# A change to a kernel

A Trainium2 kernel in Tile for eight cores. Each change is traced through the code before it is run; then its result is given, and at the end why.

## The inputs

From the reference program:

~~~python
D_MODEL = 1024
BATCH = 1
SEQ = 1024
DEPTH = 1
N_META = 16
BLOCK = 128
HEAD_DIM = 64
ROPE_THETA = 10000.0
EPS = 1e-6
NEG_INF = -1e30
SA_HEADS = 8
SA_KV_HEADS = 1
TOPK_MAX = 256
IDX_HEADS = 4
IDX_DIM = 64
SW_HEADS = 8
SW_KV_HEADS = 2
WINDOW = 128
D_FF = 2816
IN_SIZES = (
    SA_HEADS * HEAD_DIM,
    SA_KV_HEADS * HEAD_DIM,
    SA_KV_HEADS * HEAD_DIM,
    IDX_HEADS * IDX_DIM,
    IDX_DIM,
    IDX_HEADS,
    SW_HEADS * HEAD_DIM,
    SW_KV_HEADS * HEAD_DIM,
    SW_KV_HEADS * HEAD_DIM,
    D_MODEL,
    D_MODEL,
)
IN_WIDTH = int(sum(IN_SIZES))
IN_SPLITS = tuple(int(v) for v in np.cumsum(IN_SIZES)[:-1])
kernel_name = "hybrid_dsa_swa_sink_macaron_meta"
_drawn_inputs = setup_float32
def setup_float32(seed: int = 0) -> dict:
    key = jax.random.key(0)
    ks = jax.random.split(key, 20)
    f32 = jnp.float32
    nrm = lambda k, shape, fan_in: jax.random.normal(k, shape, f32) * (fan_in ** -0.5)
    gain = lambda k, shape: 1.0 + 0.01 * jax.random.normal(k, shape, f32)
    L = DEPTH
    return {
        "x": jax.random.normal(ks[0], (BATCH, SEQ, D_MODEL), f32),
        "meta_tokens": jax.random.normal(ks[1], (N_META, D_MODEL), f32),
        "norm_ffn1": gain(ks[2], (L, D_MODEL)),
        "w_ffn1_gate": nrm(ks[3], (L, D_MODEL, D_FF), D_MODEL),
        "w_ffn1_up": nrm(ks[4], (L, D_MODEL, D_FF), D_MODEL),
        "w_ffn1_down": nrm(ks[5], (L, D_FF, D_MODEL), D_FF),
        "norm_mix": gain(ks[6], (L, D_MODEL)),
        "w_in": nrm(ks[7], (L, D_MODEL, IN_WIDTH), D_MODEL),
        "sinks": 0.5 * jax.random.normal(ks[8], (L, SW_HEADS), f32),
        "w_branch_sparse": nrm(ks[9], (L, SA_HEADS * HEAD_DIM, D_MODEL), SA_HEADS * HEAD_DIM),
        "w_branch_swa": nrm(ks[10], (L, SW_HEADS * HEAD_DIM, D_MODEL), SW_HEADS * HEAD_DIM),
        "w_out": nrm(ks[11], (L, D_MODEL, D_MODEL), D_MODEL),
        "norm_ffn2": gain(ks[12], (L, D_MODEL)),
        "w_ffn2_gate": nrm(ks[13], (L, D_MODEL, D_FF), D_MODEL),
        "w_ffn2_up": nrm(ks[14], (L, D_MODEL, D_FF), D_MODEL),
        "w_ffn2_down": nrm(ks[15], (L, D_FF, D_MODEL), D_FF),
        "norm_final": gain(ks[16], (D_MODEL,)),
    }
def setup_float32(seed=0):
    import zlib
    import numpy as np
    out = dict(_drawn_inputs(seed))
    spreads = {}
    factors = {'norm_ffn1': 8.0, 'norm_mix': 8.0, 'sinks': 8.0, 'norm_ffn2': 8.0, 'norm_final': 5.712}
    for name, (base, spread) in spreads.items():
        noise = np.random.default_rng([zlib.crc32(name.encode()), seed]).standard_normal(out[name].shape)
        drawn = base * np.exp(spread * noise) if base else spread * noise
        out[name] = __import__('jax').numpy.asarray(drawn.astype(out[name].dtype))
    for name, factor in factors.items():
        out[name] = (out[name] * factor).astype(out[name].dtype)
    return out
def setup_inputs():
    return {k: jnp.asarray(v).astype(jnp.bfloat16) for k, v in setup_float32(0).items()}
~~~

## The kernel

This version passes the check below. Parts that the changes do not touch are left out, as marked.

~~~python
import ml_dtypes
import numpy as np
from concourse import mybir
import concourse.bass as bass
from concourse.kernels.custom_comms.operand import DstId, remote_transfer
from concourse.libnrt import PhysicalAddress, get_dma_mask_from_physical, logical_to_physical_core_id
BF = mybir.dt.bfloat16
F16 = mybir.dt.float16
F32 = mybir.dt.float32
AF = mybir.ActivationFunctionType
OP = mybir.AluOpType
AX = mybir.AxisListType
NK = 1040
DFF = 2816
ASC = 1.0 / 16.0
TINY = 1e-30
NTER = 8
NH = 11
def input_shard_spec():
    return {
        "w_ffn1_gate": (None, None, "hbm"),
        "w_ffn1_up": (None, None, "hbm"),
        "w_ffn1_down": (None, "hbm", None),
    }
# ... lines 25 to 55 left out
def kernel(tc, ins, outs):
# ... lines 57 to 59 left out
        def __init__(self, engine):
            self.engine = engine
        def __getattr__(self, name):
            call = getattr(self.engine, name)
            def run(*args, **kw):
                return tc.keep_in_program_order(call(*args, **kw))
            return run
    V, A, G, PE, SP = (InOrder(e) for e in (nc.vector, nc.scalar, nc.gpsimd, nc.tensor, nc.sync))
    GROUPS = [list(range(8))]
    tab_np, kpos_np, swm_np, rt_np = _tables()
    NT = tab_np.shape[-1]
# ... lines 71 to 85 left out
    BIG = {"act1", "swp", "gates", "mb"}
    with bigp as bigp, pool as pool, tpool as tpool, t4 as t4, t2 as t2, wpool as wpool, pp as pp, pp2 as pp2:
        def bank(shape, dt=F32, name="bk"):
            return pp.tile(shape, dt, name=name, tag="bk")
        def bank2(dt=F32, name="bk2"):
            return pp2.tile([128, 2, 512 if dt == F32 else 1024], dt, name=name, tag="bk2")
        def wtile(shape, name):
            return wpool.tile(shape, BF, name=name, tag="w")
        def C(shape, dt, name):
            if name in T4:
                return t4.tile(shape, dt, name=name, tag="t4")
            if name in BIG:
                return bigp.tile(shape, dt, name=name, tag="bg")
            if name in T2:
                return t2.tile(shape, dt, name=name, tag="t2")
            return pool.tile(shape, dt, name=name)
# ... lines 102 to 121 left out
        def w_cols(src, c0, n, name):
            t = wtile([128, 8, 256], name)
            SP.dma_start(out=t[:, :, 0:n], in_=src[:, c0 : c0 + n].rearrange("(k p) c -> p k c", p=128))
            return t
        def w_rows(src, r0, name, nb=2):
            t = wtile([128, 2, 1024], name)
            SP.dma_start(out=t[:, 0:nb, :], in_=src[r0 : r0 + 128 * nb, :].rearrange("(b p) c -> p b c", p=128))
            return t
# ... lines 130 to 136 left out
        def late_consts():
            SP.dma_start(out=tabs[:], in_=t_tab[bass.ds(pid * 130, 128), :])
            SP.dma_start(out=kpos[:], in_=t_kpos[:, :].broadcast_to([128, NK]))
            SP.dma_start(out=tabT[:].rearrange("p a f -> p (a f)"), in_=t_rt[bass.ds(pid * 128, 128), :])
            SP.dma_start(out=swm[:], in_=t_swm[bass.ds(pid * 128, 128), :])
            SP.dma_start(out=sink8[:], in_=ins["sinks"][:, :].broadcast_to([128, 8]))
            SP.dma_start(out=gfin[:], in_=ins["norm_final"][:].unsqueeze(0).broadcast_to([128, 1024]))
            G.tensor_copy(id32[:], idbf[:])
# ... lines 145 to 152 left out
        def heat(n, src, w=128):
            ps = bank([128, w], name="heat")
            for i in range(n):
                PE.matmul(ps[:], lhsT=ones_bf[:], rhs=src[:, 0:w], start=True, stop=True)
        tick = C([128, 32], BF, "tick")
        ticks = []
        def mark(src):
            i = len(ticks)
            ticks.append(i)
            V.tensor_copy(tick[:, i : i + 1], src)
        def heat_marked(n):
            i = len(ticks) - 1
            ps = bank([128, 512], name="heat")
            for _ in range(n):
                PE.matmul(ps[:], lhsT=ones_bf[:], rhs=tick[:, i : i + 1].broadcast_to([128, 512]), start=True, stop=True)
        def heat_wide(n):
            ps = bank([128, 512], name="heat")
            for _ in range(n):
                PE.matmul(ps[:].rearrange("p (a b) -> p a b", a=4), lhsT=ones_bf[:], rhs=idbf[:].unsqueeze(1).broadcast_to([128, 4, 128]), start=True, stop=True)
# ... lines 172 to 184 left out
        def rsq(n, P):
            A.activation(sss[n][:], sss[n][:], AF.Abs_reciprocal_sqrt, scale=1.0 / 1024.0, bias=eps[0:P, :])
# ... lines 187 to 221 left out
        CH = [(256 * c, 2) for c in range(5)] + [(1280, 1)]
        cb, cb2 = C([128, NK], F32, "cb"), C([128, NK], F32, "cb2")
        for ci, (c0, nb) in enumerate(CH):
            g_t = w_cols(ins["w_ffn1_gate"][0], c0, 128 * nb, f"f1g{ci}")
            u_t = w_cols(ins["w_ffn1_up"][0], c0, 128 * nb, f"f1u{ci}")
            for b in range(nb):
# ... lines 228 to 231 left out
                sg = tpool.tile([128, 260], F32, name="sg")
# ... lines 233 to 245 left out
        def w_in_cols(c0, name, n=256, after=None):
            wt = wtile([128, 8, 256], name)
            if after is not None:
                G.tensor_copy(wt[0:1, 0, 0:1], after)
            SP.dma_start(out=wt[:, :, 0:n], in_=wi_[:, c0 : c0 + n].rearrange("(k p) c -> p k c", p=128))
            return wt
        wk = wtile([128, 8, 256], "wk")
        for c0, at, n in ((512, 0, 64), (896, 64, 68), (576, 132, 64)):
# ... lines 254 to 263 left out
        def down1(ps, d, c0):
            for f in range(NH):
                PE.matmul(ps, lhsT=wd1[f // 2][:, f % 2, 128 * d : 128 * d + 128], rhs=act1[:, f, c0 : c0 + 130], start=(f == 0), stop=(f == NH - 1))
# ... lines 267 to 316 left out
        def own_down(t):
            own[t] = ps = bank2()
            for i in range(2):
                down1(ps[:, i, 0:130], 2 * t + i, 0)
        own_down(0)
        own_down(1)
        def add_peer(hf):
            s_ = slice(4 * hf, 4 * hf + 4)
            V.scalar_tensor_tensor(hx[:, s_, 0:128], recv[:, s_, 2:130], 0.5 / ASC, xT[:, s_, 0:128], OP.mult, OP.add)
            V.scalar_tensor_tensor(hx[:, s_, 128:130], recv[:, s_, 0:2], 0.5 / ASC, xT[:, s_, 128:130], OP.mult, OP.add)
# ... lines 327 to 330 left out
        def fin1(t):
            V.scalar_tensor_tensor(h1[:, 2 * t : 2 * t + 2, :], own[t][:, :, 0:130], 0.5 / ASC, hx[:, 2 * t : 2 * t + 2, :], OP.mult, OP.add)
            if t < 2:
                own_down(t + 2)
            if t == 1:
                add_peer(1)
        u2 = norm_T(h1, 1, 130, "u2", fin1, lambda: heat(10, idbf))
        A.activation(warm[:], eps[:], AF.Tanh)
        def rope_apply(E, src, tab, H, tag):
            t1 = tpool.tile([128, H, 64], F32, name="rt1_" + tag, tag="rt1", bufs=1)
            t2_ = tpool.tile([128, H, 64], F32, name="rt2_" + tag, tag="rt2", bufs=1)
            E.tensor_tensor(t1[:], src, tab[:, 0:64].unsqueeze(1).broadcast_to([128, H, 64]), OP.mult)
            E.tensor_tensor(t2_[:, :, 0:32], src[:, :, 32:64], tab[:, 64:96].unsqueeze(1).broadcast_to([128, H, 32]), OP.mult)
            E.tensor_tensor(t2_[:, :, 32:64], src[:, :, 0:32], tab[:, 96:128].unsqueeze(1).broadcast_to([128, H, 32]), OP.mult)
            return t1, t2_
# ... lines 346 to 348 left out
        def kproj(ps, c0, c1, rhs):
            for k in range(8):
                PE.matmul(ps, lhsT=u2[:, k, c0:c1], rhs=rhs(k), start=(k == 0), stop=(k == 7))
        def keys_mm(s_):
            held = []
            for wt, at in (((wk, w2)[s_], 0), (wks, 128 * s_)):
                ps = bank([128, 130])
                for k in range(8):
                    PE.matmul(ps[:], lhsT=wt[:, k, at : at + 128], rhs=u2[:, k, :], start=(k == 0), stop=(k == 7))
                held.append(ps)
            return held
        def keys_rope(s_, held):
            kt = [tpool.tile([128, 130], F32, name=f"kt{i}", tag=f"kt{i}", bufs=1) for i in range(2)]
            for i in range(2):
                V.tensor_tensor(kt[i][:], held[i][:], tabT[:, i, :], OP.mult)
            V.tensor_tensor(kown[s_][:], kt[0][:], kt[1][:], OP.add)
        def vals_mm(c0, c1):
            ps = bank([128, 196])
            kproj(ps[0 : c1 - c0, 0:68], c0, c1, lambda k: wk[:, k, 128:196])
            kproj(ps[0 : c1 - c0, 68:196], c0, c1, lambda k: w2[:, k, 128:256])
            return ps
# ... lines 370 to 387 left out
        KT = [C([128, 8, 130], F16, f"KT{s_}") for s_ in range(2)]
        VT = C([128, 8, 192], F16, "VT")
        VM = C([16, 192], F16, "VM")
# ... lines 391 to 398 left out
        def by_block(s_, p0, p1):
            return KT[s_][p0:p1, :, 0:128].rearrange("p c (b i) -> p b c i", b=8)
        def by_meta(s_, p0, p1):
            return KT[s_][p0:p1, :, 128:130]
        def order(E, dst, p0, p1, s_):
            E.tensor_copy(dst[p0:p1, 16:NK].rearrange("p (b c i) -> p b c i", b=8, c=8), by_block(s_, p0, p1))
            E.tensor_copy(dst[p0:p1, 0:16].rearrange("p (c i) -> p c i", c=8), by_meta(s_, p0, p1))
# ... lines 406 to 415 left out
        held = {}
        def q_proj(i, ws, t):
            if t == 0:
                held["q", i] = bank([128, 512])
            kproj(held["q", i][:, 256 * t : 256 * t + 256], 0, 128, lambda k: ws[t][:, k, :])
        S = C([128, NK], F32, "S")
# ... lines 422 to 426 left out
        for h in range(4):
            rel = t4.tile([128, 1024], F32, name="rel", tag="t4")
# ... lines 429 to 461 left out
        def q_rope(i):
            src = qsb[:, i, :].rearrange("p (h d) -> p h d", h=8)
            t1, t2_ = rope_apply(G, src, tab8, 8, "q8")
            if i == 0:
                for v in range(2):
                    G.tensor_tensor(qsr[:].rearrange("p g v d -> p v g d")[:, v], t1[:, 4 * v : 4 * v + 4, :], t2_[:, 4 * v : 4 * v + 4, :], OP.add)
            else:
                G.tensor_tensor(qar[:], t1[:], t2_[:], OP.add)
        def qs_mm():
            held["pst"] = pst = bank([128, 4, 128], F16)
            for g in range(4):
                PE.transpose(pst[:, g, :], qsr[:, g, :, :], id16[:])
        def qs_cp():
            A.copy(qsT[:].rearrange("p j g i -> p g j i"), held["pst"][:].rearrange("p g (j i) -> p g j i", j=8))
        def qa_mm():
            held["pat"] = pat = bank([64, 8, 128], F16)
            for h in range(8):
                PE.transpose(pat[:, h, :], qar[:, h, :], id16[:])
        def qa_cp():
            A.activation(qaT[0:64], held["pat"][:], AF.Copy, scale=-1.0)
# ... lines 482 to 494 left out
        def sw_max(t_):
            V.tensor_reduce(wmx[:, 4 * t_ : 4 * t_ + 4], held[t_][:].rearrange("p b (j k) -> p (b j) k", j=2), AX.X, OP.max)
        def sw_neg():
            G.tensor_scalar(wneg[:], wmx[:], sinkp[:], -1.0, OP.max, OP.mult)
            G.tensor_scalar(wsk[:], wneg[:], sinkp[:], None, OP.add)
        def sw_exp(j0, j1):
            for j in range(j0, j1):
                o = held[j // 4][:, (j % 4) // 2, 256 * (j % 2) : 256 * (j % 2) + 256]
                A.activation(swp[:, j, :], o, AF.Exp, bias=wneg[:, j : j + 1], accum_out=wsum[:, j : j + 1])
        def sw_sum():
            G.tensor_tensor(wr[:], wsk[:], wsum[:], OP.add)
        def sw_norm():
            V.reciprocal(wr[:], wr[:])
            for j in range(8):
                if j % 2 == 0:
                    A.activation(dg[:, j, :], id16[:], AF.Copy, scale=wr[:, j : j + 1])
                else:
                    G.tensor_scalar(dg[:, j, :], id16[:], wr[:, j : j + 1], 1.0, OP.mult, OP.mult)
        def sw_pv(j):
# ... lines 514 to 522 left out
            if j % 2:
                pts = tpool.tile([128, 2, 256], F16, name="pts", bufs=3)
# ... lines 525 to 527 left out
        def sw_pv2(j):
            pow_, pts = held["o"], held["pts", j]
            for v in range(2):
                for h2_ in range(2):
                    for kb in range(2):
                        kn = 16 if (j == 0 and kb == 0) else 128
                        vsrc = VM[:, 64 + 64 * v : 128 + 64 * v] if kn == 16 else VT[:, j - 1 + kb, 64 + 64 * v : 128 + 64 * v]
                        rhs = pts[0:kn, kb, 64 * v : 64 * v + 64].rearrange("p (a e i) -> p e a i", a=2, e=2)[:, h2_]
                        PE.matmul(
                            pow_[64 * h2_ : 64 * h2_ + 64, :].rearrange("p (a q) -> p a q", a=4)[:, 2 * v : 2 * v + 2, 16 * j : 16 * j + 16],
                            lhsT=vsrc, rhs=rhs, start=(kb == 0), stop=(kb == 1), skip_group_check=True,
                        )
        def gate_mm(t):
            held["g", t] = ps = bank([128, 2, 128])
            for b in range(2):
                for k in range(8):
                    PE.matmul(ps[:, b, :], lhsT=wg[t][:, k, 128 * b : 128 * b + 128], rhs=u2[:, k, 0:128], start=(k == 0), stop=(k == 7))
        def gate(t):
            A.activation(gates[:, 2 * t : 2 * t + 2, :], held["g", t][:], AF.Tanh, scale=0.5)
        sm = {}
        def s1_(name, w=1):
            if name not in sm:
                sm[name] = C([128, w], F32, "sm_" + name)
            return sm[name]
        junk = C([128, NK], BF, "junk")
        junkA = C([128, NK], BF, "junkA")
        rmax, rmin, c1, c2 = s1_("rmax"), s1_("rmin"), s1_("c1"), s1_("c2")
        A.copy(qsb[:, 0, :], held["q", 0][:])
        A.copy(vvm[:], pmv[:])
        q_rope(0)
        G.tensor_copy(vv[:, :, 0:64], VT[:, :, 0:64])
        for t in range(2):
            gate_mm(t)
        A.activation(junkA[:], S[:], AF.Sign, bias=npiv[:, 0:1], accum_out=c1[:])
        A.activation(junkA[:], S[:], AF.Sign, bias=npiv[:, 1:2], accum_out=c2[:])
        junk32 = C([128, NK], F32, "junk32")
        V.tensor_tensor_reduce(junk32[:], S[:], cb2[:], 1.0, 3e38, OP.add, OP.min, accum_out=rmin[:])
        V.tensor_reduce(rmax[:], S[:], AX.X, OP.max)
        A.copy(qsb[:, 1, :], held["q", 1][:])
        q_rope(1)
        gate(0)
        gate(1)
        g1, g2, n2, ta, tb, lob, hib, ca = (s1_(x) for x in ("g1", "g2", "n2", "ta", "tb", "lob", "hib", "ca"))
        CT = 512.0 - NK
        V.tensor_scalar(g1[:], c1[:], CT, None, OP.is_ge)
        V.tensor_scalar(g2[:], c2[:], CT, None, OP.is_ge)
        V.tensor_scalar(n2[:], c2[:], CT, None, OP.is_lt)
        V.tensor_tensor(ta[:], g2[:], g1[:], OP.subtract)
        V.tensor_scalar(tb[:], g1[:], TINY, None, OP.mult)
        V.tensor_scalar(hib[:], n2[:], -1.2 * TINY, None, OP.mult)
        V.scalar_tensor_tensor(lob[:], ta[:], -1.2 * TINY, tb[:], OP.mult, OP.add)
        V.scalar_tensor_tensor(hib[:], ta[:], TINY, hib[:], OP.mult, OP.add)
        lo, hi, wv = s1_("lo"), s1_("hi"), s1_("wv", NTER)
        NTS = 2 * NTER + 1
        ts, cnts, sbs, Ls = s1_("ts", NTS), s1_("cnts", NTS), s1_("sbs", NTER), s1_("Ls", NTER)
        V.scalar_tensor_tensor(ts[:, 0:1], rmin[:], n2[:], lob[:], OP.mult, OP.add)
        V.scalar_tensor_tensor(hi[:], rmax[:], g1[:], hib[:], OP.mult, OP.add)
        V.tensor_tensor(hi[:], hi[:], ts[:, 0:1], OP.subtract)
        V.scalar_tensor_tensor(ts[:, 2:3], hi[:], 2.0 / 3.0, ts[:, 0:1], OP.mult, OP.add)
        V.scalar_tensor_tensor(ts[:, 1:2], hi[:], 1.0 / 3.0, ts[:, 0:1], OP.mult, OP.add)
        V.tensor_scalar(wv[:], tabs[:, 265 : 265 + NTER], hi[:], None, OP.mult)
        uA, uB, bA, bB = s1_("uA"), s1_("uB"), s1_("bA"), s1_("bB")
        def first_count():
            G.tensor_scalar(c1[:], c1[:], 0.5, 0.5 * NK, OP.mult, OP.add)
            G.tensor_scalar(c2[:], c2[:], 0.5, 0.5 * NK, OP.mult, OP.add)
            G.tensor_tensor(ca[:], c2[:], cnt0[:], OP.subtract)
            G.tensor_scalar(cnt0[:], ca[:], g2[:], cnt0[:], OP.mult, OP.add)
            G.tensor_tensor(ca[:], c1[:], cnt0[:], OP.subtract)
            G.tensor_scalar(cnts[:, 0:1], ca[:], g1[:], cnt0[:], OP.mult, OP.add)
        first_count()
        beside = [
            lambda: (gate_mm(2), qs_mm(), gate_mm(3), gate(2)),
            lambda: (qs_cp(), gate(3), sw_qk(0), qa_mm(), sw_qk(1)),
            lambda: (sw_max(0), gate_mm(4)),
            lambda: (qa_cp(), gate(4), sw_max(1), sw_neg(), gate_mm(5), gate_mm(6)),
            lambda: (sw_exp(0, 2), gate(5), gate_mm(7)),
            lambda: (sw_exp(2, 5),),
            lambda: (sw_exp(5, 8), A.activation(wsk[:], wsk[:], AF.Exp), sw_sum()),
            lambda: (sw_norm(), gate(6), gate(7)),
        ]
        for k in range(NTER):
            a_, b_ = ts[:, 2 * k + 1 : 2 * k + 2], ts[:, 2 * k + 2 : 2 * k + 3]
            A.activation(junkA[:], S[:], AF.Sign, scale=-1.0, bias=b_, accum_out=sbs[:, k : k + 1])
            V.tensor_scalar(junk[:], S[:], a_, None, OP.is_ge, OP.add, accum_out=cnts[:, 2 * k + 1 : 2 * k + 2])
            if k == 0:
                L = ts[:, 0:1]
            elif k < NTER - 1:
                V.scalar_tensor_tensor(Ls[:, k : k + 1], uA[:], L, uB[:], OP.add, OP.add)
                L = Ls[:, k : k + 1]
            if k < NTER - 1:
                V.scalar_tensor_tensor(bB[:], wv[:, k + 1 : k + 2], 2.0, L, OP.mult, OP.add)
                V.tensor_tensor(bA[:], wv[:, k + 1 : k + 2], L, OP.add)
                V.tensor_scalar(uA[:], cnts[:, 2 * k + 1 : 2 * k + 2], 256.0, wv[:, k : k + 1], OP.is_ge, OP.mult)
                V.tensor_scalar(uB[:], sbs[:, k : k + 1], -CT, wv[:, k : k + 1], OP.is_le, OP.mult)
                mark(cnts[:, 2 * k + 1 : 2 * k + 2])
                V.scalar_tensor_tensor(ts[:, 2 * k + 4 : 2 * k + 5], uA[:], bB[:], uB[:], OP.add, OP.add)
                V.scalar_tensor_tensor(ts[:, 2 * k + 3 : 2 * k + 4], uA[:], bA[:], uB[:], OP.add, OP.add)
            if k > 1:
                heat_marked((0, 0, 3, 3, 4, 5, 4, 3)[k])
            beside[k]()
            if k == 0:
                heat_marked(3)
        psx = bank([128, 8, 16])
        for h in range(8):
            PE.matmul(psx[:, h, :], lhsT=qaT[:, h, :], rhs=kaT[:, 0:16], start=True, stop=True, skip_group_check=True)
        mx, mxm, mm = C([128, 8], F32, "mx"), C([128, 8], F32, "mxm"), C([128, 8, 16], F32, "mm")
        ssm = C([128, 8], F32, "ssm")
        qks, mss, Ps, tbs, pTs, pos_ = {}, {}, {}, {}, {}, {}
        def qk(h):
            qks[h] = ps = bank2()
            for c in range(2):
                PE.matmul(ps[:, c, :], lhsT=qaT[:, h, :], rhs=kaT[:, 16 + 512 * c : 528 + 512 * c], start=True, stop=True)
        def rowmax(h):
            mss[h] = ms = t4.tile([128, NK], F32, name="ms", tag="t4")
            G.tensor_copy(ms[:, 1024:NK], mm[:, h, :])
            V.tensor_tensor_reduce(
                ms[:, 0:1024], qks.pop(h)[:].rearrange("p c f -> p (c f)"), selb[:, 16:NK], 1.0, mxm[:, h : h + 1], OP.add, OP.min,
                accum_out=mx[:, h : h + 1],
            )
        def p_exp(h):
            Ps[h] = P_ = t2.tile([128, NK], BF, name="P", tag="t2")
            A.activation(P_[:], mss.pop(h)[:], AF.Exp, scale=-1.0, bias=mx[:, h : h + 1], accum_out=ssm[:, h : h + 1])
        def p_T(h):
            tbs[h] = tb = bank([128, 896], BF, name="tb")
            P_ = Ps.pop(h)
            for b in range(4):
                PE.transpose(tb[:, 128 + 128 * b : 256 + 128 * b], P_[:, 128 * b : 128 * b + 128], idbf[:])
            for b in range(4, 8):
                c0 = 640 + 64 * (b - 4)
                PE.transpose(tb[:, c0 : c0 + 64], P_[:, 128 * b : 128 * b + 128], idbf[:, 64:128])
            PE.transpose(tb[:, 0:128], P_[:, 912:NK], idbf[:])
        def p_copy(h, E):
            pTs[h] = pT = tpool.tile([128, 896], F16, name="pT", bufs=3)
            (E.copy if E is A else E.tensor_copy)(pT[:], tbs.pop(h)[:])
        def p_v(h):
            g, i = h // 4, h % 4
            if i == 0:
                pos_[g] = bank([128, 256], name="po")
            po, pT = pos_[g], pTs.pop(h)
            cs = slice(64 * i, 64 * i + 64)
            PE.matmul(po[:, cs], lhsT=pT[:, 0:128], rhs=vvm[:], start=(i == 0), stop=False, skip_group_check=True)
            for b in range(4):
                PE.matmul(po[:, cs], lhsT=pT[:, 128 + 128 * b : 256 + 128 * b], rhs=vv[:, b, 0:64], start=False, stop=False, skip_group_check=True)
            for b in range(4, 8):
                c0 = 640 + 64 * (b - 4)
                PE.matmul(po[64:128, cs], lhsT=pT[:, c0 : c0 + 64], rhs=vv[:, b, 0:64], start=False, stop=(b == 7), skip_group_check=True)
        qk(0)
        qk(1)
        def sw_values():
            for j in (0, 1, 2, 3, 4, 5):
                sw_pv(j)
            for j in (0, 1):
                sw_pv2(j)
            for j in (6, 7):
                sw_pv(j)
            for j in (2, 3, 4, 5):
                sw_pv2(j)
        def sw_last():
            sw_pv2(6)
            sw_pv2(7)
            A.copy(owT[:], held["o"][:].rearrange("p (a q) -> p a q", a=4))
            for hf in range(2):
                G.tensor_scalar(gates[:, 8 + 4 * hf : 12 + 4 * hf, :], gates[:, 8 + 4 * hf : 12 + 4 * hf, :], 1.0, 1.0, OP.add, OP.mult)
        lm, cm, cnt = s1_("lm", NTS), s1_("cm", NTS), s1_("cnt")
        V.tensor_scalar(cnts[:, 1:NTS].rearrange("p (k t) -> p k t", t=2)[:, :, 1], sbs[:], -0.5, 0.5 * NK, OP.mult, OP.add)
        V.tensor_scalar(lm[:], cnts[:], 256.0, -2e30, OP.is_lt, OP.mult)
        V.tensor_tensor_reduce(cm[:], lm[:], ts[:], 1.0, -3e38, OP.add, OP.max, accum_out=lo[:])
        V.tensor_scalar(lm[:], cnts[:], 256.0, 1e6, OP.is_lt, OP.mult)
        V.tensor_scalar(junk32[:], S[:], lo[:], -2e30, OP.is_lt, OP.mult)
        V.tensor_tensor_reduce(cm[:], lm[:], cnts[:], 1.0, 3e38, OP.add, OP.min, accum_out=cnt[:])
        V.tensor_tensor(junk32[:], junk32[:], S[:], OP.subtract)
        m8, ex, oh, thr = s1_("m8", 8), s1_("ex"), s1_("oh", 8), s1_("thr")
        V.tensor_scalar(ex[:], cnt[:], -255.0, None, OP.add)
        sw_values()
        V.max(m8[:], junk32[:])
        V.tensor_scalar(oh[:], tabs[:, 257:265], ex[:], -2e30, OP.is_ge, OP.mult)
        V.tensor_tensor_reduce(s1_("oj", 8)[:], oh[:], m8[:], 1.0, -3e38, OP.subtract, OP.max, accum_out=thr[:])
        selb = C([128, NK], BF, "selb")
        def select(a, b):
            V.tensor_scalar(selb[:, a:b], S[:, a:b], thr[:], 1e30, OP.is_lt, OP.mult)
        select(0, 16)
        select(16, 528)
        V.tensor_tensor(mm[:], psx[:], selb[:, 0:16].unsqueeze(1).broadcast_to([128, 8, 16]), OP.add)
        select(528, NK)
        V.tensor_reduce(mxm[:], mm[:], AX.X, OP.min)
        rin = C([128, 8, 1], F32, "rin")
        on = C([128, 8, 64], F16, "on")
        oT = C([128, 4, 128], F16, "oT")
        def finish_heads(g):
            s_ = slice(4 * g, 4 * g + 4)
            pv4 = pos_[g][:].rearrange("p (h d) -> p h d", h=4)
            V.reciprocal(rin[:, s_, 0], ssm[:, s_])
            V.tensor_tensor(on[:, s_, :], pv4, rin[:, s_, :].broadcast_to([128, 4, 64]), OP.mult)
        def heads_T(g):
            pot = bank([128, 2, 128], F16)
            for i in range(2):
                PE.transpose(pot[:, i, :], on[:, 4 * g + 2 * i : 4 * g + 2 * i + 2, :], id16[:])
            A.copy(oT[:, 2 * g : 2 * g + 2, :], pot[:])
        def branch(ps, wt, o_, ks, halves=range(2), dds=range(4)):
            for hf in halves:
                for dd in dds:
                    d = 4 * hf + dd
                    for k in ks:
                        PE.matmul(
                            ps[hf][:, 0:512].rearrange("p (d q) -> p d q", d=4)[:, dd, :], lhsT=wt[k // 2][:, k % 2, 128 * d : 128 * d + 128],
                            rhs=o_[:, k, :], start=(k == 0 and dd == 0), stop=(k == 3), skip_group_check=True,
                        )
        mb = C([128, 8, 128], F32, "mb")
        heat_wide(3)
        for h in range(8):
            rowmax(h)
            if h < 6:
                qk(h + 2)
            if h in (4, 5, 6):
                p_copy(h - 3, V)
            p_exp(h)
            if h == 2:
                p_copy(0, A)
            if h == 0:
                sw_last()
                heat_wide(1)
            if h >= 1:
                p_T(h - 1)
            if 4 <= h < 7:
                p_v(h - 4)
            if h in (2, 3):
                if h == 2:
                    held["pb"] = bank([128, 512], name="pb")
                branch([held["pb"]], wbw, owT, range(4), [0], range(2 * h - 4, 2 * h - 2))
                if h == 3:
                    A.copy(mb[:, 0:4, :], held["pb"][:].rearrange("p (d q) -> p d q", d=4))
            if h == 6:
                p_v(3)
        G.tensor_tensor(mb[:, 0:4, :], mb[:, 0:4, :], gates[:, 8:12, :], OP.mult)
        p_copy(4, V)
        p_copy(5, V)
        p_copy(6, V)
        finish_heads(0)
        pbt = bank2()
        pbh = {1: pbt[:, 0, :]}
        branch(pbh, wbw, owT, range(4), [1], range(2))
        p_v(4)
        p_T(7)
        p_copy(7, V)
        p_v(5)
        p_v(6)
        p_v(7)
        finish_heads(1)
        heads_T(0)
        V.tensor_copy(tick[:, 31:32], mb[:, 3, 127:128])
        branch(pbh, wbw, owT, range(4), [1], range(2, 4))
        V.tensor_tensor(mb[:, 4:8, :], pbh[1].rearrange("p (d q) -> p d q", d=4), gates[:, 12:16, :], OP.mult)
        heads_T(1)
        pa = [bank2() for _ in range(2)]
        pah = [t[:, 0, :] for t in pa]
        for hf in range(2):
            branch(pah, wbs, oT, range(2), [hf])
            branch(pah, wbs, oT, range(2, 4), [hf])
        A.activation(warm[:], eps[:], AF.Abs_reciprocal_sqrt)
        mg = C([128, 8, 128], F16, "mg")
        def merge_a(t):
            s_ = slice(2 * t, 2 * t + 2)
            ma = tpool.tile([128, 2, 128], F32, name="ma", bufs=4)
            pv_ = pah[t // 2].rearrange("p (d q) -> p d q", d=4)[:, 2 * (t % 2) : 2 * (t % 2) + 2, :]
            V.scalar_tensor_tensor(ma[:], gates[:, s_, :], 1.0, pv_, OP.add, OP.mult)
            return lambda E: E.tensor_tensor(mg[:, s_, :], ma[:], mb[:, s_, :], OP.add)
        merge_a(0)(V)
        m1, m3 = merge_a(1), merge_a(3)
        m3(G)
        m1(V)
        merge_a(2)(V)
        h2 = C([128, 8, 128], F32, "h2")
        pw = [bank([128, 2, 128]) for _ in range(4)]
        def out_mm(t, i, k):
            d = 2 * t + i
            PE.matmul(
                pw[t][:, i, :], lhsT=wo[k // 2][:, k % 2, 128 * d : 128 * d + 128], rhs=mg[:, k, :],
                start=(k == 0 and i == 0), stop=(k == 7), skip_group_check=True,
            )
        for k in range(4):
            for d in range(8):
                out_mm(d // 2, d % 2, k)
        for d in range(8):
            for k in range(4, 8):
                out_mm(d // 2, d % 2, k)
        def fin2(t):
            V.scalar_tensor_tensor(h2[:, 2 * t : 2 * t + 2, :], pw[t][:], 0.5, h1[:, 2 * t : 2 * t + 2, 0:128], OP.mult, OP.add)
        u3 = norm_T(h2, 2, 128, "u3", fin2, lambda: heat(10, idbf))
        A.activation(warm[:], warm[:], AF.Silu)
        h2r = C([128, 1024], F32, "h2r")
        acc = [bank([128, 512], name="acc") for _ in range(2)]
        pend = None
        nch = DFF // 256
        def down2(a, wdt, ch):
            for b in range(2):
                for hf in range(2):
                    PE.matmul(
                        acc[hf][:], lhsT=a[:, b, :], rhs=wdt[:, b, 512 * hf : 512 * hf + 512],
                        start=(ch == 0 and b == 0), stop=(ch == nch - 1 and b == 1),
                    )
        for ch in range(nch):
            g_t = w_cols(ins["w_ffn2_gate"][0], 256 * ch, 256, f"f2g{ch}")
            u_t = w_cols(ins["w_ffn2_up"][0], 256 * ch, 256, f"f2u{ch}")
            d_t = w_rows(ins["w_ffn2_down"][0], 256 * ch, f"f2d{ch}")
            gu = bank2()
            order_ = [(s_, b, k) for s_ in range(2) for b in range(2) for k in range(8)]
            if ch == 0:
                order_.sort(key=lambda t: t[2])
            for s_, b, k in order_:
                PE.matmul(
                    gu[:, s_, 128 * b : 128 * b + 128], lhsT=(g_t, u_t)[s_][:, k, 128 * b : 128 * b + 128], rhs=u3[:, k, :],
                    start=(k == 0 and b == 0), stop=(k == 7), skip_group_check=True,
                )
            sg = tpool.tile([128, 256], F32, name="sg")
            a = tpool.tile([128, 2, 128], F16, name="act2")
            A.activation(sg[:], gu[:, 0, 0:256], AF.Silu)
            V.scalar_tensor_tensor(a[:].rearrange("p b f -> p (b f)"), sg[:], ASC, gu[:, 1, 0:256], OP.mult, OP.mult)
            if pend is not None:
                down2(*pend)
            pend = (a, d_t, ch)
            if ch == 1:
                for hf in range(2):
                    ps = bank([128, 512])
                    for d in range(4):
                        PE.transpose(ps[:, 128 * d : 128 * d + 128], h2[:, 4 * hf + d, :], id32[:])
                    V.tensor_copy(h2r[:, 512 * hf : 512 * hf + 512], ps[:])
        A.activation(warm[:], eps[:], AF.Abs_reciprocal_sqrt)
        NY = 4
        W = 1024 // NY
        Ys = [wtile([128, 8, W], f"Y{t}") for t in range(NY)]
        for t in range(NY):
            G.memset(Ys[t][:, 1:8, :], 0.0)
        down2(*pend)
        h3 = C([128, 1024], F32, "h3")
        z = C([128, 1024], F32, "z")
        ssum, rf = C([128, 2], F32, "ssum"), C([128, 1], F32, "rf")
        for hf in range(2):
            sl = slice(512 * hf, 512 * hf + 512)
            V.scalar_tensor_tensor(h3[:, sl], acc[hf][:], 0.5 / ASC, h2r[:, sl], OP.mult, OP.add)
            A.activation(sqj[:, sl], h3[:, sl], AF.Square, accum_out=ssum[:, hf : hf + 1])
        V.tensor_tensor(z[:, 0:512], h3[:, 0:512], gfin[:, 0:512], OP.mult)
        V.tensor_tensor(rf[:], ssum[:, 0:1], ssum[:, 1:2], OP.add)
        A.activation(rf[:], rf[:], AF.Abs_reciprocal_sqrt, scale=1.0 / 1024.0, bias=eps[:])
        with tc.collective(replica_groups=GROUPS, shared_outs=[t[:] for t in Ys], sems=NY) as cc:
            for t in range(NY):
                sl = slice(W * t, W * t + W)
                if t < 2:
                    A.activation(Ys[t][:, 0, :], z[:, sl], AF.Copy, scale=rf[:])
                else:
                    V.scalar_tensor_tensor(Ys[t][:, 0, :], h3[:, sl], rf[:], gfin[:, sl], OP.mult, OP.mult)
            for arm in tc.SwitchCoreId([mybir.EngineType.Pool], n=512):
                r = arm.logical % 8
                home = arm.logical - r
                def phys(q):
                    return logical_to_physical_core_id(home + q, arm.node_id_4, trn_type="TRN2")
                if r == 0:
                    arrivals = sum(get_dma_mask_from_physical(phys(q), phys(0)).bit_count() for q in range(1, 8))
                    cc.wait_entry_barrier(synchronizes=[t[:] for t in Ys])
                    for t in range(NY):
                        cc.wait_inc(cc.sems[t], arrivals, acquire=[Ys[t][:]])
                    continue
                dst = phys(0)
                pa = PhysicalAddress.from_phys(dst)
                mask = get_dma_mask_from_physical(arm.pa.phys, dst)
                for t in range(NY):
                    cc.remote_dma_fused([
                        remote_transfer(
                            dst_ids=[DstId(rid=pa.rid, pnc=pa.pnc)], dma_engine_mask=mask, remote_sem=cc.sems[t].sem,
                            src=Ys[t][:, 0, :], dst=Ys[t][:, r, :],
                        )
                    ])
        for t in range(NY):
            SP.dma_start(out=out[0, :, W * t : W * t + W].rearrange("(p c) d -> p c d", c=8), in_=Ys[t][:])
~~~

## The check

Each version is built for the chip and then run in the instruction-level simulator with its race detector on. The run must end, and the outputs must be finite and agree with the reference within bounds. A version can fail by a data race, a semaphore race, a deadlock, NaN or inf, wrong values, a read of memory that it has not written, or a refusal by the build. The simulator fills memory that was never written with NaN and refuses most reads of bytes that still belong to an earlier tile. Tile gives a tile its slot at its first write; tiles of one tag take their slots in the order in which the code first writes them, while other ready work may be reordered; a deadlock over slots is found when the kernel is built. The race detector takes semaphore waits and drains, with what follows from them, as order. Queue order serves between TensorE's matmuls and transposes, except in the row-tile case below; on another engine it does not order a compute instruction's write after an earlier compute instruction's read, whatever the distance. It also counts as data races, when nothing orders them, two engines on one PSUM bank and 32-partition quadrant, reads included; two matmuls from different row tiles of one tiling mode into one bank and quadrant; and two Pool instructions in which different Q7 cores both read or both write the same 16 partitions, the cores being counted from each operand's start partition. A wait on an engine's compute instruction covers its earlier compute instructions. Most reads of SBUF or PSUM bytes last written under another tensor's name are refused, padding included.

## Change 1, to the kernel above

~~~diff
--- before.py
+++ after.py
@@ -738,7 +738,7 @@
             rowmax(h)
             if h < 6:
                 qk(h + 2)
-            if h in (4, 5, 6):
+            if h in (4, 5):
                 p_copy(h - 3, V)
             p_exp(h)
             if h == 2:
@@ -756,9 +756,8 @@
                 branch([held["pb"]], wbw, owT, range(4), [0], range(2 * h - 4, 2 * h - 2))
                 if h == 3:
                     A.copy(mb[:, 0:4, :], held["pb"][:].rearrange("p (d q) -> p d q", d=4))
-            if h == 6:
-                p_v(3)
         G.tensor_tensor(mb[:, 0:4, :], mb[:, 0:4, :], gates[:, 8:12, :], OP.mult)
+        p_copy(3, V)
         p_copy(4, V)
         p_copy(5, V)
         p_copy(6, V)
@@ -766,8 +765,9 @@
         pbt = bank2()
         pbh = {1: pbt[:, 0, :]}
         branch(pbh, wbw, owT, range(4), [1], range(2))
+        p_v(3)
+        p_T(7)
         p_v(4)
-        p_T(7)
         p_copy(7, V)
         p_v(5)
         p_v(6)
~~~

### Trace

1. The diff, in order.
   - Hunk 1: the loop tuple `(4, 5, 6)` becomes `(4, 5)`, so `p_copy(3, V)` leaves trip h = 6. It touches `tb` of head 3 (PSUM, tag "bk") and `pT` (SBUF, `bufs=3`).
   - Hunk 2: `if h == 6: p_v(3)` is removed. `p_copy(3, V)` is now the first of four Vector copies after the loop. It touches `pTs`, `tbs` and `pos_[0]`.
   - Hunk 3: `p_v(3)` and `p_T(7)` are written after the two-dd `branch(pbh, ...)`, with `p_v(4)` after them. It touches `pos_[0]` columns 192:256, `pT` of heads 3 and 4, `tb` of head 7.
   - The line between hunks 2 and 3, `finish_heads(0)`, is unchanged and keeps its place.

2. Hunk 1, operands. `p_copy(3, V)` pops `tbs[3]`, written by `p_T(3)` at h = 4, so the Python key exists. Trips: h = 2 copies head 0 on ScalarE, h = 4 copies head 1, h = 5 head 2, h = 6 none. Vector may read bf16 PSUM and write fp16 SBUF, so the instruction is legal.

3. Do more live `tb` tiles block the loop? `p_T(3)`, `p_T(4)`, `p_T(5)`, `p_T(6)` run at h = 4, 5, 6, 7. Heads 3 to 6 plus `pos_[0]` can now hold five "bk" tiles. The pool's size is in left-out lines.
   If `p_T(6)` has to wait for a slot, it waits for `p_copy(3, V)`, which follows `rowmax(7)` on Vector. `rowmax(7)` needs `qk(7)`, issued at h = 5, ahead of `p_T(6)` on TensorE. No ring follows from four slots, and the verdict does not need this count.

4. Hunk 2, slots of `pT`. Three slots, first writes in code order:
   - head 0 slot 0, freed by `p_v(0)` (h = 4);
   - head 1 slot 1, freed by `p_v(1)` (h = 5);
   - head 2 slot 2, freed by `p_v(2)` (h = 6);
   - head 3, head 4, head 5 take those three slots after the loop;
   - head 6 needs a fourth, so one of heads 3, 4, 5 must be released first.
   The readers are `p_v(3)`, `p_v(4)`, `p_v(5)`, all now written after the copies. TensorE is wrapped in `InOrder`, so `p_v(3)` is the earliest. Hence `p_copy(6, V)` waits for `p_v(3)`. In the version before, `p_v(3)` stood in trip h = 6 and this wait was met.

5. Can `p_v(3)` run before `p_copy(6, V)`? Its inputs are ready: `pT` of head 3 comes from `p_copy(3, V)`, and `vvm` and `vv` are old. The `branch(pbh, ...)` ahead of it needs a `bank2` slot, released by `rowmax` calls earlier on Vector. So far nothing blocks it. Its output remains: `po[:, cs]` with i = 3, `cs` = 192:256 of `pos_[0]`.

6. Who else touches those columns? `finish_heads(0)` forms `pv4 = pos_[g][:].rearrange("p (h d) -> p h d", h=4)` and executes `V.tensor_tensor(on[:, s_, :], pv4, ...)`, reading all 256 columns. It is now written before `p_v(3)`. Two consequences:
   - the recorded dependency is reversed: the matmuls of `p_v(3)` write after this read, so they wait for it;
   - the read itself would find columns 192:256 with no head-3 values, since only heads 0 to 2 have written that tile.

7. Does the wait close a ring? `finish_heads(0)` is on Vector after `p_copy(6, V)`, and `V` is wrapped by `tc.keep_in_program_order`. So:
   - `p_copy(6, V)` waits for a `pT` slot, thus for `p_v(3)`;
   - `p_v(3)` waits for the read in `finish_heads(0)`, or at least may not be placed ahead of it;
   - `finish_heads(0)` waits behind `p_copy(6, V)`.
   The ring is closed, and no other release breaks it: `p_v(4)` and `p_v(5)` stand behind `p_v(3)` on TensorE. Three slots are one too few on every schedule.

8. Hunk 3, the rest. `p_T(7)` still precedes `p_copy(7, V)`, and `p_v(4)` opens `pos_[1]` with `start=(i == 0)` as before. `p_v(4)` moving behind `p_T(7)` alters no operand. `finish_heads(1)` follows `p_v(7)`, so group 1 keeps its order. These places close.

9. Weighing. Two faults share one cause, `p_v(3)` written after `finish_heads(0)`. The premature read of `po` columns 192:256 would be an unwritten or stale read in the simulator, but it is reached only if scheduling succeeds. The ring over the `pT` slots is certain and is met first, since slots are settled when the kernel is built. The forecast is a deadlock reported by the build.

Verdict before the run: it deadlocks (chance of passing: 2 in 100).

### Result

The version deadlocked.

~~~text
concourse.bass_interp.DeadlockException: Deadlock detected!
Tile f2d4_2525 (needed by I-2526, InstDMACopy from kernel.py::65) is waiting for a slot of tag 'w' of pool 'wp' (bufs=22); all of that tag's slots are held by f2d0_2329, f2d1_2372, f2d2_2431, f2d3_2478, f2g0_2325, f2g1_2368, f2g2_2427, f2g3_2474, f2g4_2521, f2u0_2327, f2u1_2370, f2u2_2429, f2u3_2476, f2u4_2523, wbs0_1223, wbs1_1225, wbw0_1219, wbw1_1221, wo0_1227, wo1_1229, wo2_1231, wo3_1233.
Tile pT_2068 (needed by I-2069, InstTensorCopy from kernel.py::65) is waiting for a slot of tag 'pT' (without tag= or offset=, a tile's tag is its name) of pool 'tp' (bufs=3); all of that tag's slots are held by pT_2062, pT_2064, pT_2066.
If the tiles on a line above must be live at the same time, raise bufs= for their tag or give some of them another tag.
Core 0, ins I-2070, InstReciprocal from kernel.py::65 deadlocked waiting for instruction I-2069, InstTensorCopy from kernel.py::65 to start in instruction I-2070
Core 0, ins I-2071, InstTensorTensor from kernel.py::65 deadlocked waiting for instruction I-2070, InstReciprocal from kernel.py::65 to complete in instruction I-2071
Core 0, ins I-2085, InstMatmult from kernel.py::65 deadlocked waiting for instruction I-2071, Ins
~~~

## Trying a fix

Step 7 found this ring: pT_2062, pT_2064 and pT_2066 are heads 3 to 5, I-2069 is p_copy(6, V), I-2070 and I-2071 are finish_heads(0), and I-2085, where the message is cut, falls by count in p_v(3). The repair writes p_v(3) directly after p_copy(3, V).

~~~diff
--- before.py
+++ after.py
@@ -759,4 +759,5 @@
         G.tensor_tensor(mb[:, 0:4, :], mb[:, 0:4, :], gates[:, 8:12, :], OP.mult)
         p_copy(3, V)
+        p_v(3)
         p_copy(4, V)
         p_copy(5, V)
@@ -766,5 +767,4 @@
         pbh = {1: pbt[:, 0, :]}
         branch(pbh, wbw, owT, range(4), [1], range(2))
-        p_v(3)
         p_T(7)
         p_v(4)
~~~

p_v(3) now needs only p_copy(3, V), so it frees the slot for head 6, and finish_heads(0) reads four finished heads. p_copy(7, V) later takes head 4's slot after p_v(4). With likely four bk slots, p_T(6) waits for p_copy(3, V), which needs nothing from it; p_T(7) and pos_[1] follow copies 4 to 6. No second ring shows, though the pool sizes in left-out lines leave a small risk. Chance of passing: 93 in 100.

The patched version passed the check.

The run confirms that the ring is gone and that no second fault shows in the check; the patched version was not run on a chip. The patch cures the fault. It gives up one part of the change: `p_v(3)` no longer stands behind the first two `branch(pbh, ...)` groups on TensorE. The forecast's "needs only p_copy(3, V)" is too narrow: it also reads `vvm` and `vv` and queues behind `p_T(6)`. The "likely four bk slots" is a guess at left-out lines.

## Why change 1 failed

The rule that decides the case: a fourth tile of a tag with three slots waits for the last use of an earlier one, and that use may not wait for anything behind the fourth tile's first write. The slot count comes from `bufs=3`; the rest comes from `InOrder` on both engines and from the write to `pos_[0]` that may not pass a read written before it. The held `w` slots are a consequence, since stalled TensorE releases no weights. Before the change, `p_v(3)` stood in trip h = 6, ahead of both `p_copy(6, V)` and `finish_heads(0)`.

On a chip. The build stops while the instructions are being ordered, so no program exists and nothing reaches a chip.

The trace in hindsight. Steps 4, 6 and 7 decided it: three slots, the reversed order on `pos_[0]`, and Vector program order closing the ring. The message bears out the three held tiles and the chain behind them.

Step 3's five tiles recount correctly as heads 3 to 6 plus `pos_[0]`. The size of tag "bk" is left out, but the message's slot lines name no wait on that tag. Step 5 found nothing blocking `p_v(3)` "so far", and steps 6 and 7 supplied the blocker.

The second fault, the read of columns 192:256 before head 3 is accumulated, never ran. The patched version does not have it, because `p_v(3)` precedes `finish_heads(0)` there.

To carry over. When a consumer is moved later past copies that share a small tag, count the live tiles at each copy, then follow the releasing instruction's other dependencies, including a reader of its output tile that it has now been moved behind.
